# A change to a kernel

A Trainium2 kernel in raw Bass. Each change is traced through the code before it is run; then its result is given, and at the end why.

## The inputs

From the reference program:

~~~python
D_MODEL = 1024
BATCH = 1
SEQ = 256
DEPTH = 1
RET_HEADS = 4
RET_V_DIM = D_MODEL // 2 // RET_HEADS
RET_QK_DIM = RET_V_DIM // 2
RET_CHUNK = 128
ATT_HEAD_DIM = 64
ATT_HEADS = D_MODEL // 2 // ATT_HEAD_DIM
DILATED_CONFIGS = ((128, 1), (512, 4), (2048, 16))
N_EXPERTS = 16
EC_CAPACITY_FACTOR = 2
D_FF_EXPERT = 2048
RET_QK_W = RET_HEADS * RET_QK_DIM
RET_V_W = RET_HEADS * RET_V_DIM
ATT_W = ATT_HEADS * ATT_HEAD_DIM
MIX_WIDTH = RET_V_W + ATT_W
IN_PROJ_WIDTH = 2 * RET_QK_W + 2 * RET_V_W + 3 * ATT_W
RMS_EPS = 1e-6
GN_EPS = 1e-5
MASK_VALUE = -1e30
DEPTH_2 = 2
P_DIM = 256
D_FF = 2816
ML_HEADS = 4
ML_QK_DIM = 64
ML_V_DIM = 128
ML_CHUNK = 64
SW_Q_HEADS = 8
SW_KV_HEADS = 2
SW_HEAD_DIM = 64
WINDOW = 128
REL_BUCKETS = 32
REL_MAX_DIST = 128
EPS = 1e-6
ML_QK_W = ML_HEADS * ML_QK_DIM
ML_V_W = ML_HEADS * ML_V_DIM
SW_Q_W = SW_Q_HEADS * SW_HEAD_DIM
SW_KV_W = SW_KV_HEADS * SW_HEAD_DIM
_drawn_inputs = setup_inputs
def setup_inputs(seed=0):
    out = dict(first_inputs(seed))
    for name, value in second_inputs(seed + 1).items():
        if name != "x":
            out[name + "_2"] = value
    return out
def setup_inputs(seed=0):
    import zlib
    import numpy as np
    out = dict(_drawn_inputs(seed))
    spreads = {}
    factors = {'g_pre_mix': 3.146,
     'g_post_ffn': 8.0,
     'b_igate_2': 200.0,
     'ml_out_norm_2': 3.366,
     'q_norm_2': 8.0,
     'k_norm_2': 8.0,
     'sinks_2': 198.662,
     'ple_norm_2': 52.507,
     'rel_bias_2': 2.764,
     'ffn2_norm_2': 3.596}
    for name, (base, spread) in spreads.items():
        noise = np.random.default_rng([zlib.crc32(name.encode()), seed]).standard_normal(out[name].shape)
        drawn = base * np.exp(spread * noise) if base else spread * noise
        out[name] = __import__('jax').numpy.asarray(drawn.astype(out[name].dtype))
    for name, factor in factors.items():
        out[name] = (out[name] * factor).astype(out[name].dtype)
    return out
~~~

## The kernel

This version passes the check below. Parts that the changes do not touch are left out, as marked.

~~~python
import numpy as np
import concourse.bass as bass
from concourse import mybir
from contextlib import ExitStack
F32 = mybir.dt.float32
ROUNDED = mybir.dt.float32r
ALU = mybir.AluOpType
ACT = mybir.ActivationFunctionType
AX = mybir.AxisListType
P = 128
D = 1024
TOK = 256
NT = TOK // P
KT = D // P
# ... lines 15 to 17 left out
NE, CAP, FE = 16, 32, 2048
GROUP = 4
NQ = NE // GROUP
# ... lines 21 to 26 left out
R = 6
SLOT = 2048
ADA_WIDTH = 4 * 512
ADA_SLOTS = 6 * D // ADA_WIDTH * KT
WIN_PIECES = 6
# ... lines 32 to 41 stand in the diff
FFN_SLOTS = 3 * FFN_STEPS
FFN_PAIRS = FFN_STEPS // 2
FFN_UNITS = 3 * FFN_SUBS
UNIT = 1024
UNIT_BUFFERS = 4
# ... lines 47 to 50 left out
OFF_Z = OFF_FFN1 + FFN_SLOTS
OFF_WA = OFF_Z + 2 * len(Z_PIECES)
OFF_WB = OFF_WA + 2
OFF_WO = OFF_WB + 2
OFF_FFN2 = OFF_WO + 4
# ... lines 56 to 62 stand in the diff
CONST_AT, _n = {}, 0
for _name, _width in CONST_PARTS:
    CONST_AT[_name] = (_n, _width)
    _n += _width
# ... lines 67 to 72 stand in the diff
for _name, _width in PAR_PARTS:
    PAR_AT[_name] = (_n, _width)
    _n += _width
NPAR = _n
NORMS = ("ffn1", "mix", "ffn2", "ple")
# ... lines 78 to 81 left out
def split_turn(name, l):
    return turned_turn(name, l) - turned_turn("ffn1", 0)
# ... lines 84 to 88 left out
def turned_turn(name, l=0):
    first, layer = ("pre", "y", "moe"), ("ffn1", "mix", "mixed", "ffn2", "ple")
    if name in first:
        return first.index(name)
    return l * len(layer) + (len(first) + layer.index(name))
# ... lines 94 to 100 left out
class InOrder:
# ... lines 102 to 107 left out
    def wait_ge(self, signal, value):
        self.settle()
        self.program.wait_ge(signal, value)
    def run(self, instruction, *args, **kwargs):
        self.settle()
        self.open = True
        return instruction(*args, **kwargs)
# ... lines 115 to 119 left out
def build(nc, a, const, skew, out):
    ctx = ExitStack()
    with ctx:
        S = Signals(nc, ctx)
        def sb(name, shape):
            return ctx.enter_context(nc.sbuf_tensor(name, shape, F32))
# ... lines 126 to 133 stand in the diff
        hn = sb("hn", [P, NT, D])
        hT = sb("hT", [P, KT, TOK])
        zeros = sb("zeros", [P, TOK])
        halves = sb("halves", [P, 24])
        eps_rms = sb("eps_rms", [P, 24])
        eps_group = sb("eps_group", [P, 8])
        spare = sb("spare", [P, 4])
        ms = sb("ms", [P, NT])
        ms_post = sb("ms_post", [P, NT])
        head_ms = sb("head_ms", [P, 8])
        head_mean = sb("head_mean", [P, 8])
        cur = sb("cur", [P, NPAR])
# ... lines 146 to 152 stand in the diff
                self.at = at
            def take(self, *dims):
                n = int(np.prod(dims))
                v = arena[:, self.at:self.at + n]
                self.at += n
                assert self.at <= ARENA, self.at
                if len(dims) == 2:
                    v = v.rearrange("p (a b) -> p a b", a=dims[0])
                elif len(dims) == 3:
                    v = v.rearrange("p (a b c) -> p a b c", a=dims[0], b=dims[1])
                return v
        def con(name, a_=None):
            at, n = CONST_AT[name]
            v = cst[:, at:at + n]
            return v.rearrange("p (a b) -> p a b", a=a_) if a_ else v
        def p_(name):
            at, n = PAR_AT[name]
            return cur[:, at:at + n]
        ident = con("ident")
        def slot(pos, *dims):
# ... lines 173 to 178 stand in the diff
        g_pre, g_post, g_pre_f, g_post_f = (wide[:, i, :] for i in range(4))
        small = first.take(64)
        c_col, c_tanh, silu_c = small[:, 0:8], small[:, 8:16], small[:, 16:24]
        lgt, lg_m, lg_a, lg = small[:, 24:32], small[:, 32:40], small[:, 40:48], small[:, 48:56]
        bucket = Region(first.at).take(3 * P)
# ... lines 184 to 187 left out
        ada_rows = [hn[:, 0, 0:512]] + [hT[:, 2 * i:2 * i + 2, :].rearrange("p k n -> p (k n)") for i in (1, 2)]
# ... lines 189 to 196 left out
        att_stat = first.take(3, ATT_H, NT)
        decay = arena[:, 0:RET_H * NT * TOK].rearrange("p (h n) -> p h n", h=RET_H)
        rg_tanh = qkT.rearrange("p a n -> p (a n)").rearrange("p (t n) -> p t n", t=NT)
        rel = scores[:, 0:2, :]
        ln_count, dist = cur[:, 0:NT * TOK], p_rows.rearrange("p t n -> p (t n)")
# ... lines 202 to 207 stand in the diff
        aff = router.take(NT, NE)
        place = router.take(NT, NE)
        rt_stat = router.take(3, NT)
        top8 = router.take(8)
        affT = router.take(TOK)
        chosen = router.take(TOK)
        count = router.take(TOK)
        e_act = router.take(512)
        assert router.at <= 5 * D
        gate_f = mod[:, 5, :]
        e_tanh = onehot[:, 0, :, :].rearrange("p e c -> p (e c)")
        e_hid = onehot[:, 1, :, :].rearrange("p e c -> p (e c)")
# ... lines 220 to 226 stand in the diff
        lay = Region(0)
        gates = lay.take(8, TOK)
        mqkT = lay.take(4, TOK)
        mva = lay.take(NT, ML_H, ML_DV + 1)
# ... lines 231 to 234 left out
        sqT = hn[:, 0, :].rearrange("p (a n) -> p a n", a=4)
# ... lines 236 to 255 left out
        def unit(part, u, *dims):
            n = int(np.prod(dims)) if dims else UNIT
            v = units[:, part, u % UNIT_BUFFERS, 0:n]
            return v.rearrange("p (k n) -> p k n", k=dims[0]) if len(dims) == 2 else v
        def half_slot(u, width):
            n = 2 * width if width < D else D
            return slot(POS_LAYER + u // 2, 2 * n)[:, (u % 2) * n:(u % 2 + 1) * n], n
        block = ctx.enter_context(nc.Block())
        FILLS = LAYER_SLOTS // R
        @block.sync
        def _(sp):
# ... lines 267 to 272 stand in the diff
                dst = slot(pos, *src.shape[1:])
                sp.dma_start(dst, src).then_inc(S[f"slot{pos % R}_full"], 16)
            w_ada = a["w_ada"][0].rearrange("(p k) n -> p k n", k=KT)
            w_in = a["w_in"][0].rearrange("(p k) n -> p k n", k=KT)
            w_out = a["w_out"][0].rearrange("(p k) n -> p k n", k=KT)
            def columns(pos, w, col, width):
                for half in range(2):
                    fill(pos + half, w[:, 4 * half:4 * half + 4, col:col + width])
            def ada_fill(i):
                fill(pos_ada(i), w_ada[:, i % KT, ADA_WIDTH * (i // KT):ADA_WIDTH * (i // KT + 1)])
            for i in range(KT):
                ada_fill(i)
            for j in range(WIN_PIECES):
                columns(pos_win(j), w_in, 512 * j, 512)
                for i in range(KT + 3 * j, min(KT + 3 * j + 3, ADA_SLOTS)):
# ... lines 288 to 304 stand in the diff
                    def step(i, at, before):
                        for part in range(2):
                            fill(at + part, wi_l[:, :, bass.ds(i * FFN_STEP + part * DFF, FFN_STEP)], before)
                        fill(at + 2, a[wo][l, bass.ds(i * FFN_STEP, FFN_STEP), :].rearrange(
                            "(u p) n -> p u n", u=2), before)
                    with sp.Fori(0, FFN_PAIRS) as b:
                        for i in range(2):
                            step(b * 2 + i, pos + 3 * i, l * LAYER_SLOTS + b * R)
                    step(FFN_STEPS - 1, pos + 3 * (FFN_STEPS - 1), l * LAYER_SLOTS)
                def rows_of(w, pos, k):
# ... lines 315 to 325 left out
                rows_of("w_out_2", POS_LAYER + OFF_WO, KT)
                ffn(POS_LAYER + OFF_FFN2, "ffn2_wi_2", "ffn2_wo_2")
                rows_of("w_ple_gate_2", POS_LAYER + OFF_PLE, KT)
            sp.wait_ge(S["x_layer"], NT * (LAYERS + 1))
            sp.dma_start(out[0].rearrange("(t p) d -> p t d", p=P), x[:, :, :]).then_inc(S["stored"], 16)
            sp.wait_ge(S["stored"], 16)
        @block.gpsimd
        def _(pool):
            nc.gpsimd.memset(zeros[:, :], 0.0).then_inc(S["zeros"], 1)
            nc.gpsimd.memset(halves[:, :], -0.5).then_inc(S["halves"], 1)
            nc.gpsimd.memset(eps_rms[:, :], 1e-6).then_inc(S["halves"], 1)
# ... lines 337 to 343 stand in the diff
                nc.gpsimd.tensor_tensor(src, src, eps[:, 0:n], ALU.add)
                nc.gpsimd.drain()
                nc.gpsimd.tensor_tensor(src, src, halves[:, 0:n], ALU.pow).then_inc(S[signal], 1)
            def row_root(name, l=0):
                into = ms_post if name in ("post", "last") else ms
# ... lines 349 to 352 left out
            row_root("post")
            row_root("moe")
# ... lines 355 to 362 left out
        used = lambda pos: pos
        @block.scalar
        def _(program):
# ... lines 366 to 378 left out
            def square_sums(rows, into, need, values, scale=1.0 / 32):
                for t in range(NT):
                    act.wait_ge(S[need], values[t])
                    last = activation(hn[:, t, :], rows(t), ACT.Square, scale=scale,
                                        accum_out=into[:, t:t + 1])
                last.then_inc(S["mean_squares"], 1)
            def two_banks(b):
                return PS[:, b:b + 2, :].rearrange("p b n -> p (b n)")
# ... lines 387 to 390 left out
            activation(mod[:, 0, :], two_banks(0), ACT.Copy).then_inc(S["ada_copied"], 1)
            act.wait_ge(S["relb_masked"], 1)
            program.dma_start(relb[0:BUCKETS, :], a["rel_bias_2"]).then_inc(S["relb_full"], 16)
            for name, dst in (("bucket", bucket), ("rel_pos", rel[:, 0, :]), ("rel_neg", rel[:, 1, :]),
                              ("dist", dist), ("ln_count", ln_count)):
                at, n = CONST_AT[name]
                program.dma_start(dst, const[:, at:at + n]).then_inc(S[name + "_full"], 16)
            for i, name in enumerate(("g_post_mix", "g_pre_ffn", "g_post_ffn")):
                program.dma_start(wide[:, i + 1, :], row(a[name][0])).then_inc(S["gains_full"], 16)
            def ada_copy(h):
                act.wait_ge(S["ada"], h + 2)
                activation(mod[:, 2 + h // 2, 512 * (h % 2):512 * (h % 2) + 512], PS[:, 6 + h % 2, :],
                           ACT.Copy).then_inc(S["ada_copied"], 1)
            def plain_hT(name, base):
                for b in (0, 2):
                    act.wait_ge(S["turned"], 4 * turned_turn(name) + b + 1)
                    activation(hT[:, 2 * b:2 * b + 2, :], PS[:, base + b, :], ACT.Copy).then_inc(S["hT"], 1)
# ... lines 408 to 413 left out
            activation(rep, PS[:, 0:8, 0:3 * P], ACT.Copy).then_inc(S["rep_copied"], 1)
# ... lines 415 to 419 left out
            for j, dst in ((0, qkT), (2, rg), (4, akT)):
                act.wait_ge(S["slot_used"], used(pos_win(j) + 2))
                activation(dst.rearrange("p a n -> p (a n)"), two_banks(2 * (j % 3)), ACT.Copy).then_inc(
# ... lines 423 to 437 left out
            def att_copy(h):
# ... lines 439 to 441 left out
                activation(scores[:, 2 + h % 2, :], PS[:, h % 2, :], ACT.Copy).then_inc(S["att_pT"], 1)
# ... lines 443 to 448 left out
            plain_hT("y", 4)
            square_sums(lambda t: two_banks(2 * t), ms_post, "slot_used",
                        (used(POS_WOUT + 4),) * 2)
            act.wait_ge(S["x_mid"], 1)
# ... lines 453 to 459 stand in the diff
                last = activation(aff[:, t, :], PS[:, 0, NE * t:NE * t + NE], ACT.Exp,
                                    bias=rt_stat[:, 0, t:t + 1], accum_out=rt_stat[:, 1, t:t + 1])
            last.then_inc(S["aff_exp"], 1)
            for k in range(0, KT, 2):
# ... lines 464 to 484 stand in the diff
                S["band_full"], 16)
            def split_hi(u, weights, slot_pos, first_use, base, fills):
                if u >= UNIT_BUFFERS:
                    act.wait_ge(S["unit_used"], base + (u - UNIT_BUFFERS + 1))
                if first_use:
                    act.wait_ge(S[f"slot{slot_pos % R}_full"], fills + 16 * (slot_pos // R + 1))
                activation(unit(0, u, *weights.shape[1:]), weights, ACT.Copy).then_inc(S["unit_hi"], 1)
            def halves_hi(us, width, base, fills):
                for u in us:
                    split_hi(u, half_slot(u, width)[0], POS_LAYER + u // 2, u % 2 == 0, base, fills)
            def gate_up_hi(off, c, base, fills):
# ... lines 496 to 501 left out
            def norm(name, need, values, l, also=lambda: None):
# ... lines 503 to 505 left out
                activation(hn[:, 0, :], x[:, 0, :], ACT.Copy, scale=ms[:, 0:1]).then_inc(S["hn"], 1)
            def norm_T_hi(name, l):
                for b in range(4):
                    act.wait_ge(S["turned"], 4 * turned_turn(name, l) + (b + 1))
# ... lines 510 to 528 left out
            for l in act.loop(LAYERS):
                before = l * LAYER_UNITS
# ... lines 531 to 540 left out
                for name, src in (("b_i", "b_igate_2"), ("b_f", "b_fgate_2")):
                    program.dma_start(p_(name)[0:ML_H, :], a[src][l].rearrange("(h o) -> h o", o=1)).then_inc(
# ... lines 543 to 545 left out
                for name, src in (("q_gain", "q_norm_2"), ("k_gain", "k_norm_2"), ("sink", "sinks_2")):
                    program.dma_start(p_(name), row(a[src][l])).then_inc(S["par_full"], 16)
# ... lines 548 to 554 left out
                def piece_done(j):
                    act.wait_ge(S["unit_used"], before + 2 * (OFF_Z + 2 * j + 2))
# ... lines 557 to 561 left out
                activation(mqkT, PS[:, 0:4, 0:TOK], ACT.Copy).then_inc(S["mqkT"], 1)
# ... lines 563 to 566 left out
                activation(sq[:, :, 0:384], PS[:, 4:6, 0:384], ACT.Copy).then_inc(S["sq_copied"], 1)
# ... lines 568 to 573 left out
                activation(mo.rearrange("p t n -> p (t n)"), two_banks(4), ACT.Tanh, scale=0.5).then_inc(
                    S["mo"], 1)
                act.wait_ge(S["tq"], l + 1)
                activation(sqT.rearrange("p a n -> p (a n)"), two_banks(6), ACT.Copy).then_inc(S["sqT"], 1)
# ... lines 578 to 587 left out
                def sw_copy(h):
# ... lines 589 to 591 left out
                    activation(sw_pT[:, h % 2, :], PS[:, 1, 0:3 * P], ACT.Copy).then_inc(S["sw_pT"], 1)
# ... lines 593 to 617 left out
                activation(hT_split[:, 0, 4:8, :].rearrange("p k n -> p (k n)"), two_banks(2), ACT.Copy).then_inc(
                    S["hT_b_hi"], 1)
                act.wait_ge(S["tr_a"], l + 1)
                activation(hT_split[:, 0, 0:4, :].rearrange("p k n -> p (k n)"), two_banks(0), ACT.Copy).then_inc(
# ... lines 622 to 634 left out
                activation(pT, PS[:, 0, :].rearrange("p (j n) -> p j n", j=2), ACT.Copy).then_inc(S["pT"], 1)
                norm_T_hi("ple", l)
                halves_hi(stage_units(OFF_PLE, 4, 4), D, before, layer_fills)
                act.wait_ge(S["unit_used"], before + LAYER_UNITS)
                for t in range(NT):
                    activation(ga[:, t, :], two_banks(2 * t), ACT.Tanh, scale=0.5).then_inc(S["ple_tanh"], 1)
        @block.vector
        def _(program):
            V = nc.vector
            dve = InOrder(V, program)
            tt = lambda *args, **kwargs: dve.run(V.tensor_tensor, *args, **kwargs)
            ts = lambda *args, **kwargs: dve.run(V.tensor_scalar, *args, **kwargs)
            stt = lambda *args, **kwargs: dve.run(V.scalar_tensor_tensor, *args, **kwargs)
            def wide_of(v, n):
                return v.unsqueeze(len(v.shape)).to_broadcast(list(v.shape) + [n])
# ... lines 650 to 654 left out
            ts(c_wide, wide_of(silu_c, 32), 0.5, None, ALU.mult).then_inc(S["c_wide"], 1)
            dve.wait_ge(S["decay_full"], 32)
            ts(lg_m, lgt, 0.0, None, ALU.min)
            stt(lg_a, lg_m, -2.0, lgt, ALU.mult, ALU.add).then_inc(S["lg_abs"], 1)
            def ada_row(chunk, bias):
                dve.wait_ge(S["slot_used"], used(pos_ada(KT * (chunk + 1) - 1) + 1))
                tt(ada_rows[chunk], PS[:, (7, 6, 7)[chunk], :], bias, ALU.add).then_inc(S["ada_row"], 1)
# ... lines 662 to 674 left out
            last.then_inc(S["hn"], NT)
            def plain_hT(name, base):
                for b in (1, 3):
                    dve.wait_ge(S["turned"], 4 * turned_turn(name) + b + 1)
# ... lines 679 to 691 left out
            for j, dst in ((1, rv), (3, aqT), (5, av)):
                dve.wait_ge(S["slot_used"], used(pos_win(j) + 2))
# ... lines 694 to 713 left out
            tt(yc, ret_out, wide_of(by_head(head_mean[:, :]), RET_DV), ALU.add).then_inc(S["gn_read"], 1)
            stt(heads(hn[:, :, HALF:D], RET_H), yc, 1.0 / RET_DV, yc, ALU.mult, ALU.mult)
            dve.run(V.reduce_sum, by_head(head_ms[:, :]), heads(hn[:, :, HALF:D], RET_H), AX.X).then_inc(S["var_ret"], 1)
# ... lines 717 to 721 left out
            for h in range(ATT_H):
# ... lines 723 to 728 left out
                stt(s_h, PS[:, 4 + h % 2, :].rearrange("p (t n) -> p t n", t=NT), DH ** -0.5, att_bias,
                    ALU.mult, ALU.add)
                dve.run(V.tensor_reduce, att_stat[:, 0, h, :], s_h, AX.X, ALU.max, negate=True).then_inc(S["att_scores"], 1)
            dve.wait_ge(S["att_p"], ATT_H)
            dve.run(V.reciprocal, att_stat[:, 2, :, :], att_stat[:, 1, :, :])
            dve.wait_ge(S["att_av"], ATT_H)
            tt(heads(hn[:, :, HALF:D], ATT_H), heads(PS[:, 2:4, :], ATT_H),
               wide_of(att_stat[:, 2, :, :].rearrange("p h t -> p t h"), DH), ALU.mult).then_inc(S["hn"], NT)
            plain_hT("y", 4)
            dve.wait_ge(S["ada_copied"], 1 + ATT_H)
            dve.wait_ge(S["gains_full"], 48)
# ... lines 740 to 753 stand in the diff
            for t in range(NT):
# ... lines 755 to 760 stand in the diff
            dve.wait_ge(S["aff_exp"], 1)
            dve.run(V.reciprocal, rt_stat[:, 2, :], rt_stat[:, 1, :])
            tt(aff, aff, wide_of(rt_stat[:, 2, :], NE), ALU.mult).then_inc(S["aff"], 1)
            dve.wait_ge(S["affT_ps"], 1)
            dve.run(V.tensor_copy, affT[0:NE, :], PS[0:NE, 1, 0:TOK])
            for i in range(CAP // 8):
                dve.run(V.max, top8[0:NE, :], affT[0:NE, :])
                dve.run(V.match_replace, affT[0:NE, :], top8[0:NE, :], affT[0:NE, :], -1.0)
            ts(chosen[0:NE, :], affT[0:NE, :], -1.0, None, ALU.is_equal)
            dve.run(V.tensor_tensor_scan, count[0:NE, :], chosen[0:NE, :], zeros[0:NE, :], 0.0, ALU.add, ALU.add)
            tt(count[0:NE, :], count[0:NE, :], chosen[0:NE, :], ALU.mult)
            ts(affT[0:NE, :], count[0:NE, :], 1.0, None, ALU.subtract).then_inc(S["place_rows"], 1)
# ... lines 773 to 798 stand in the diff
            def norm_T_rest(name, l):
                for b in range(4):
                    dve.wait_ge(S["hT_hi"], 4 * split_turn(name, l) + (b + 1))
                    for k in (2 * b, 2 * b + 1):
                        last = stt(hT_split[:, 1, k, :], PS[:, 4 + b, (k % 2) * TOK:(k % 2) * TOK + TOK],
                                   1.0 if name == "mixed" else p_(name)[:, k:k + 1],
                                   hT_split[:, 0, k, :].bitcast(F32), ALU.mult, ALU.subtract)
                    last.then_inc(S["hT"], 1)
            def split_rest(u, weights, base):
                dve.wait_ge(S["unit_hi"], base + (u + 1))
                dims = weights.shape[1:]
                tt(unit(1, u, *dims), weights, unit(0, u, *dims).bitcast(F32), ALU.subtract).then_inc(
# ... lines 811 to 819 left out
            def ffn_hidden(off, hidden, base):
                def sub(c, hidden, base):
# ... lines 822 to 826 left out
                    tt(hid_split[:, 1, c % 2, :], act_, hid_split[:, 0, c % 2, :].bitcast(F32),
                       ALU.subtract).then_inc(S["f_hid"], 1)
# ... lines 829 to 838 left out
            def add_rows(scale, signal):
                for t in range(NT):
                    stt(x[:, t, :], PS[:, 2 * t:2 * t + 2, :].rearrange("p b n -> p (b n)"), scale, x[:, t, :],
                        ALU.mult, ALU.add).then_inc(S[signal], 1)
            for l in dve.loop(LAYERS):
                before = l * LAYER_UNITS
# ... lines 845 to 853 left out
                def used_to(off):
                    dve.wait_ge(S["unit_used"], before + 2 * off)
# ... lines 856 to 866 left out
                ts(G(1), PS[0:ML_H, 7, 0:TOK], p_("b_f")[0:ML_H, :], None, ALU.add).then_inc(S["gate_f"], 1)
                ts(G(2), G(1), 0.0, None, ALU.min)
                stt(G(3), G(2), -2.0, G(1), ALU.mult, ALU.add).then_inc(S["f_abs"], 1)
# ... lines 870 to 873 left out
                dve.run(V.tensor_copy, sv, PS[:, 0:2, 2 * P:3 * P]).then_inc(S["sk_copied"], 1)
# ... lines 875 to 880 left out
                tt(G(2), G(6), G(1), ALU.add).then_inc(S["scan"], 1)
# ... lines 882 to 888 left out
                dve.run(V.reduce_sum, qk_ms[:, 16:20], tmp_k, AX.X).then_inc(S["ms_qk"], 1)
                piece_rest(4)
                used_to(OFF_Z + 8)
                dve.run(V.tensor_copy, mva[:, :, :, 0:ML_DV], heads(PS[:, 2:4, :], ML_H)).then_inc(S["mva"], 1)
# ... lines 893 to 902 left out
                dve.run(V.tensor_copy, skT.rearrange("p g n -> p (g n)"), PS[:, 1, :]).then_inc(S["skT"], 1)
                dve.wait_ge(S["ml_cols_ps"], l + 1)
                dve.run(V.tensor_copy, ml_cols[:, 0, :, :], PS[:, 0, 0:8].rearrange("p (t h) -> p t h", t=NT)).then_inc(
# ... lines 906 to 922 left out
                tt(sw_stat[:, 2, :, :], sw_stat[:, 0, :, :], wide_of(p_("sink"), NT), ALU.add).then_inc(
# ... lines 924 to 935 left out
                tt(heads(hn[:, :, HALF:D], SW_H), heads(PS[:, 6:8, :], SW_H),
                   wide_of(sw_stat[:, 3, :, :].rearrange("p h t -> p t h"), DH), ALU.mult).then_inc(S["h_b"], 1)
                for h in range(ML_H):
                    dve.wait_ge(S["ml_exp"], l * ML_H + h + 1)
                    dve.wait_ge(S["ml_s"], l * ML_H + h + 1)
                    stt(ml_w[:, h, :], ml_w[:, h, :], 64 ** -0.5, PS[:, h, :], ALU.mult, ALU.mult).then_inc(
# ... lines 942 to 959 left out
                dve.run(V.reduce_sum, by_head(head_ms[:, :]), heads(sq, ML_H), AX.X).then_inc(S["ms_ha"], 1)
# ... lines 961 to 965 left out
                tt(hn[:, :, 0:HALF], hn[:, :, 0:HALF], mo, ALU.mult).then_inc(S["h_a"], 1)
                for half, name, bank in ((1, "hT_b", 2), (0, "hT_a", 0)):
                    dve.wait_ge(S[name + "_hi"], l + 1)
                    part = hT_split[:, :, 4 * half:4 * half + 4, :].rearrange("p i k n -> p i (k n)")
                    tt(part[:, 1, :], PS[:, bank:bank + 2, :].rearrange("p b n -> p (b n)"),
                       part[:, 0, :].bitcast(F32), ALU.subtract).then_inc(S[name], 1)
# ... lines 972 to 980 left out
                for t in range(NT):
                    stt(gb[:, t, :], gb[:, t, :], 1.0, PS[:, 2 * t:2 * t + 2, :].rearrange("p b n -> p (b n)"),
                        ALU.add, ALU.mult)
                    stt(hn[:, t, :], ga[:, t, :], 0.5, gb[:, t, :], ALU.mult, ALU.add).then_inc(S["hn"], 1)
# ... lines 985 to 1006 left out
                for t in range(NT):
                    stt(x[:, t, :], ga[:, t, :], 0.5, x[:, t, :], ALU.mult, ALU.add).then_inc(S["x_layer"], 1)
        @block.tensor
        def _(pe):
            mm = nc.tensor.matmul
            def full(pos, fills=0):
                pe.wait_ge(S[f"slot{pos % R}_full"], fills + 16 * (pos // R + 1))
            def transpose_rows(name, base, l=0, also=None):
                pe.wait_ge(S["hn"], NT * (turned_turn(name, l) + 1))
# ... lines 1016 to 1023 left out
            def rows_product(pos, slots, per_slot, banks, fills, lhs, signal=True):
                n_k = slots * per_slot
                for s in range(slots):
# ... lines 1027 to 1034 left out
                    last.then_inc(S["slot_used"], 1)
            hT_tile = lambda k, t: hT[:, k, t * P:(t + 1) * P]
            pe.wait_ge(S["c_wide"], 1)
            def ada_product(i):
                chunk, k = i // KT, i % KT
                full(pos_ada(i))
                for g in range(4):
                    last = mm(PS[32 * g:32 * g + 32, (7, 6, 7)[chunk], :], c_wide[:, k, :],
                              slot(pos_ada(i), SLOT)[:, 512 * g:512 * g + 512], start=(k == 0), stop=(k == KT - 1),
                              tile_position=(0, 32 * g))
                last.then_inc(S["slot_used"], 1)
# ... lines 1046 to 1056 left out
            pe.wait_ge(S["hT"], 4 * (turned_turn("pre") + 1))
# ... lines 1058 to 1064 left out
            for j in range(WIN_PIECES):
                pos = pos_win(j)
# ... lines 1067 to 1080 left out
                last.then_inc(S["slot_used"], 2)
# ... lines 1082 to 1138 left out
            pe.wait_ge(S["hT"], 4 * (turned_turn("y") + 1))
            rows_product(POS_WOUT, 4, 2, 0, 0, hT_tile)
            transpose_rows("moe", 4)
            pe.wait_ge(S["hT"], 4 * (turned_turn("moe") + 1))
            pe.wait_ge(S["router_full"], 16)
            for t in range(NT):
                for k in range(KT):
                    last = mm(PS[:, 0, t * NE:(t + 1) * NE], hT_tile(k, t), w_router[:, k, :], start=(k == 0),
                              stop=(k == KT - 1))
            last.then_inc(S["logits"], 1)
            pe.wait_ge(S["aff"], 1)
            for t in range(NT):
                last = nc.tensor.transpose(PS[0:NE, 1, t * P:(t + 1) * P], aff[:, t, :], ident)
            last.then_inc(S["affT_ps"], 1)
            pe.wait_ge(S["place_rows"], 1)
            for t in range(NT):
# ... lines 1155 to 1188 stand in the diff
                        if s == 0:
# ... lines 1190 to 1216 stand in the diff
                    passes = [mm(out, lhs[i], rhs[j], start=start and i + j == 0, stop=stop and i == 1, **flags)
                              for i, j in ((0, 0), (0, 1), (1, 0))]
                    return passes[0], passes[-1]
                def take(u):
                    pe.wait_ge(S["unit_split"], l * LAYER_UNITS + (u + 1))
                def halves_product(us, first_k, n_k, width, outs, turn=None):
                    per_unit = half_slot(0, width)[1] // width
                    for n, u in enumerate(us):
                        take(u)
                        for kk in range(per_unit):
# ... lines 1227 to 1230 left out
                            for m, (out_, lhs, rhs) in enumerate(outs(w, k)):
                                first, last = split_mm(out_, lhs, rhs, start=(k == 0), stop=(k == n_k - 1))
                                if u % 2 == 1 and kk + m == 0:
                                    first.then_inc(S["slot_used"], 1)
# ... lines 1235 to 1242 left out
                def ffn(off, hidden, base, turn):
                    for b in range(4):
                        mm(PS[:, b, 0:2], zeros[0:1, 0:P], zeros[0:1, 0:2], start=True, stop=False,
                           skip_group_check=True)
                    def up(c, base, turn=None):
                        for part in range(2):
                            n = 2 * off + gate_unit(c) + part
                            pe.wait_ge(S["unit_split"], base + (n + 1))
                            for k in range(KT):
# ... lines 1252 to 1257 left out
                                if k == 0 and c % 2 == 1:
                                    first.then_inc(S["slot_used"], 1)
                            last.then_inc(S["unit_used"], 1)
                    def down(c, hidden, base):
# ... lines 1262 to 1264 left out
                        for t in range(NT):
                            for half in range(2):
# ... lines 1267 to 1271 left out
                                if t + half == 0 and c % 2 == 1:
                                    first.then_inc(S["slot_used"], 1)
# ... lines 1274 to 1302 left out
                pe.wait_ge(S["gate_f"], l + 1)
# ... lines 1304 to 1325 left out
                def sw_s_(h):
# ... lines 1327 to 1329 left out
                    mm(PS[:, 0, TOK:3 * P], q_h[:, 0:P], k_h[:, 0:P], start=True, stop=True).then_inc(
                        S["sw_sc"], 1)
                def sw_av(h):
# ... lines 1333 to 1337 left out
                    mm(PS[:, 7, h * DH:(h + 1) * DH], sw_pT[:, h % 2, P:TOK], v(1), start=False, stop=True).then_inc(
# ... lines 1339 to 1383 left out
                def branch_T(lo, bank, signal):
# ... lines 1385 to 1389 left out
                    last.then_inc(S[signal], 1)
# ... lines 1391 to 1451 left out
def kernel(**inputs):
# ... lines 1453 to 1456 left out
    for name in _INS:
        v = np.ascontiguousarray(inputs[name])
        arrays[f"in_{name}"] = v
        args[name] = nc.dram_tensor(f"in_{name}", v.shape, mybir.dt.from_np(v.dtype), kind="ExternalInput").ap()
# ... lines 1461 to 1467 left out
~~~

## The check

Each version is built for the chip and then run in the instruction-level simulator with its race detector on. The run must end, and the outputs must be finite and agree with the reference within bounds. A version can fail by a data race, a semaphore race, a deadlock, NaN or inf, wrong values, a read of memory that it has not written, or a refusal by the build. The simulator fills memory that was never written with NaN and refuses most reads of bytes that still belong to an earlier tile.

## Change 1, to the kernel above

~~~diff
--- before.py
+++ after.py
@@ -32,10 +32,12 @@
 pos_win = lambda j: KT + 5 * j
 pos_ada = lambda i: i if i < KT else pos_win((i - KT) // 3) + 2 + (i - KT) % 3
 POS_WOUT = pos_ada(ADA_SLOTS - 1) + 1
-POS_MOE = POS_WOUT + 4
-EXPERT_SLOTS = 24
+POS_LAYER = POS_WOUT + 4
+BIG = 6
+BIG_SLOT = 2 * SLOT
+EXPERT_SLOTS = 12
 GROUP_SLOTS = GROUP * EXPERT_SLOTS
-POS_LAYER = POS_MOE + NE * EXPERT_SLOTS
+MOE_SLOTS = NE * EXPERT_SLOTS
 FFN_STEP = 256
 FFN_STEPS = DFF // FFN_STEP
 FFN_SUBS = 2 * FFN_STEPS
@@ -56,7 +58,7 @@
 OFF_PLE = OFF_FFN2 + FFN_SLOTS
 LAYER_SLOTS = OFF_PLE + 4
 LAYER_UNITS = 2 * LAYER_SLOTS
-assert LAYER_UNITS % UNIT_BUFFERS == 0 and LAYER_SLOTS % R == 0 and GROUP_SLOTS % R == 0 and 2 * 3 == R and FFN_STEPS % 2 == 1
+assert LAYER_UNITS % UNIT_BUFFERS == 0 and LAYER_SLOTS % R == 0 and GROUP_SLOTS % BIG == 0 and MOE_SLOTS % BIG == 0 and 2 * 3 == R and FFN_STEPS % 2 == 1
 CONST_PARTS = [("ident", P), ("causal", NT * TOK), ("cap_iota", CAP), ("minus_row", ML_H * P),
                ("rel_pos", NT * TOK), ("rel_neg", NT * TOK), ("ln_count", NT * TOK),
                ("dist", NT * TOK), ("bucket", 3 * P)]
@@ -67,6 +69,8 @@
 NCONST = _n
 NKEPT = CONST_AT["rel_pos"][0]
 ARENA = 14488
+ONEHOT_AT = KT * NE + NQ * TOK
+HN_SPLIT_AT = 6 * D + KT * NE * CAP
 PAR_PARTS = [("ffn1", KT), ("mix", KT), ("ffn2", KT), ("ple", KT), ("b_i", 1), ("b_f", 1),
              ("ml_gain", ML_H * ML_DV), ("q_gain", DH), ("k_gain", DH), ("sink", SW_H)]
 PAR_AT, _n = {}, 0
@@ -126,8 +130,10 @@
         def sb_rounded(name, shape):
             return ctx.enter_context(nc.sbuf_tensor(name, shape, ROUNDED))
         ring = sb("ring", [P, R, SLOT])
-        units = sb_rounded("units", [P, 2, UNIT_BUFFERS, UNIT])
-        hT_split = sb_rounded("hT_split", [P, 2, KT, TOK])
+        shared_at = nc.sbuf_base
+        moe_ring = sb("moe_ring", [P, 3, BIG_SLOT])
+        units = nc.alloc_sbuf_tensor_at("units", [P, 2, UNIT_BUFFERS, UNIT], ROUNDED, offset=shared_at)
+        hT_split = nc.alloc_sbuf_tensor_at("hT_split", [P, 2, KT, TOK], ROUNDED, offset=shared_at + 8 * UNIT_BUFFERS * UNIT)
         hid_split = sb_rounded("hid_split", [P, 2, 2, TOK])
         cst = sb("cst", [P, NKEPT])
         x = sb("x", [P, NT, D])
@@ -146,7 +152,10 @@
         relb = sb("relb", [BUCKETS + 1, SW_H])
         wide = sb("wide", [P, 4, D])
         p_rows = sb("p_rows", [P, NT, TOK])
+        arena_at = nc.sbuf_base
         arena = sb("arena", [P, ARENA])
+        hn_split = nc.alloc_sbuf_tensor_at("hn_split", [P, 2, NT, D], ROUNDED, offset=arena_at + 4 * HN_SPLIT_AT)
+        onehot_rounded = nc.alloc_sbuf_tensor_at("onehot_rounded", [P, NT, NE, CAP], ROUNDED, offset=arena_at + 4 * ONEHOT_AT)
         PS = ctx.enter_context(nc.psum_tensor("PS", [P, 8, 512], F32))
         class Region:
             def __init__(self, at):
@@ -173,6 +182,15 @@
             n = int(np.prod(dims))
             v = ring[:, pos % R, 0:n]
             return v.rearrange("p (a b) -> p a b", a=dims[0]) if len(dims) == 2 else v
+        def ring_pair(m):
+            return (POS_LAYER + 2 * (m - 3)) % R
+        def big(i, *dims):
+            m = i % BIG
+            if m < 3:
+                v = moe_ring[:, m, :]
+            else:
+                v = ring[:, ring_pair(m):ring_pair(m) + 2, :].rearrange("p a n -> p (a n)")
+            return v.rearrange("p (a b) -> p a b", a=dims[0])
         first = Region(0)
         mod = first.take(6, D)
         moe_start = 5 * D
@@ -202,6 +220,7 @@
         router = Region(0)
         w_router = router.take(KT, NE)
         GT = router.take(NQ, TOK)
+        assert router.at == ONEHOT_AT
         onehot = router.take(NT, NE * CAP).rearrange("p t (e c) -> p t e c", e=NE)
         gated = router.take(NT, NE * CAP).rearrange("p t (e c) -> p t e c", e=NE)
         xe = router.take(KT, CAP)
@@ -220,7 +239,9 @@
         e_hT = gated[:, 0, :, :].rearrange("p e c -> p (e c)").rearrange("p (s n) -> p s n", s=4)
         moe = Region(6 * D)
         xeT = moe.take(KT, NE * CAP)
-        Y = moe.take(NQ, D)
+        assert moe.at == HN_SPLIT_AT
+        Y = moe.take(D)
+        GT_group = moe.take(TOK)
         ffn = Region(0)
         f_tanh = ffn.take(2, TOK)
         f_act = ffn.take(2, TOK)
@@ -267,6 +288,8 @@
             def fill(pos, src, before=0):
                 if pos >= R:
                     sp.wait_ge(S["slot_used"], before + (pos - R + 1))
+                if POS_LAYER <= pos < POS_LAYER + R:
+                    sp.wait_ge(S["big_used"], BIG + MOE_SLOTS - 2 + (pos - POS_LAYER) // 2)
                 n = 1
                 for s in src.shape[1:]:
                     n *= s
@@ -288,17 +311,21 @@
                     ada_fill(i)
             for i in range(4):
                 fill(POS_WOUT + i, w_out[:, 2 * i:2 * i + 2, :])
+            def big_fill(i, src, before):
+                if 3 <= i < BIG:
+                    sp.wait_ge(S["slot_used"], POS_LAYER - R + 2 * (i - 3) + 2)
+                sp.wait_ge(S["big_used"], before + (i + 1))
+                sp.dma_start(big(i, *src.shape[1:]), src).then_inc(S[f"big{i % BIG}_full"], 16)
             with sp.Fori(0, NQ) as q:
                 for r in range(GROUP):
-                    pos = POS_MOE + r * EXPERT_SLOTS
-                    for w, at in (("w_gate_e", 0), ("w_up_e", KT)):
+                    at = r * EXPERT_SLOTS
+                    for part, w in enumerate(("w_gate_e", "w_up_e")):
                         rows = a[w][0, q * GROUP + r].rearrange("(p k) n -> p k n", k=KT)
-                        for k in range(KT):
-                            fill(pos + at + k, rows[:, k, :], q * GROUP_SLOTS)
+                        for i in range(KT // 2):
+                            big_fill(at + part * (KT // 2) + i, rows[:, 2 * i:2 * i + 2, :], q * GROUP_SLOTS)
                     rows = a["w_down_e"][0, q * GROUP + r].rearrange("(j p s) n -> p j s n", j=4, s=4)
                     for j in range(4):
-                        for s in range(2):
-                            fill(pos + 2 * KT + 2 * j + s, rows[:, j, 2 * s:2 * s + 2, :], q * GROUP_SLOTS)
+                        big_fill(at + KT + j, rows[:, j, :, :], q * GROUP_SLOTS)
             with sp.Fori(0, LAYERS) as l:
                 def ffn(pos, wi, wo):
                     wi_l = a[wi][l].rearrange("(p k) n -> p k n", k=KT)
@@ -337,7 +364,8 @@
             nc.gpsimd.memset(eps_group[:, :], 1e-5).then_inc(S["halves"], 1)
             nc.gpsimd.memset(relb[:, :], MASKED).then_inc(S["relb_masked"], 1)
             nc.gpsimd.memset(spare[:, 0:1], 0.0).then_inc(S["xe_free"], 1)
-            nc.gpsimd.memset(spare[:, 1:2], 0.0).then_inc(S["y_copied"], 1)
+            nc.gpsimd.memset(spare[:, 1:2], 0.0).then_inc(S["combined"], 1)
+            nc.gpsimd.memset(spare[:, 2:3], 0.0).then_inc(S["big_used"], BIG)
             def inverse_root(need, turn, src, eps, signal):
                 pool.wait_ge(S[need], turn)
                 n = src.shape[1]
@@ -453,7 +481,10 @@
             program.dma_start(w_router, a["w_router"][0].rearrange("(p k) e -> p k e", k=KT)).then_inc(
                 S["router_full"], 16)
             square_sums(lambda t: x[:, t, :], ms, "x_mid", (1, 2))
+            act.wait_ge(S["hn"], NT * (turned_turn("moe") + 1))
+            activation(hn_split[:, 0, 0, :], hn[:, 0, :], ACT.Copy).then_inc(S["hn_hi"], 1)
             plain_hT("moe", 4)
+            activation(hn_split[:, 0, 1, :], hn[:, 1, :], ACT.Copy).then_inc(S["hn_hi"], 1)
             act.wait_ge(S["logits"], 1)
             act.wait_ge(S["logits_max"], 1)
             for t in range(NT):
@@ -464,21 +495,22 @@
                 act.wait_ge(S["gathered"], k + 1)
                 activation(xeT[:, k, :], PS[:, k, :], ACT.Copy).then_inc(S["xeT"], 1)
             act.wait_ge(S["GT_ps"], 1)
-            activation(GT.rearrange("p q n -> p (q n)"), two_banks(0), ACT.Copy).then_inc(S["GT"], 1)
+            activation(GT.rearrange("p q n -> p (q n)"), two_banks(4), ACT.Copy).then_inc(S["GT"], 1)
             for q in act.loop(NQ):
                 for r in range(GROUP):
-                    pos = POS_MOE + r * EXPERT_SLOTS
-                    before = q * GROUP_SLOTS
-                    act.wait_ge(S["slot_used"], before + used(pos + KT))
+                    before = BIG + q * GROUP_SLOTS + r * EXPERT_SLOTS
+                    act.wait_ge(S["big_used"], before + KT // 2)
                     activation(e_tanh, PS[:, 2, :], ACT.Tanh, scale=0.5).then_inc(S["e_tanh"], 1)
                     act.wait_ge(S["e_tr"], q * GROUP + r + 1)
                     activation(e_hT.rearrange("p s n -> p (s n)"), PS[:, 4, :], ACT.Copy).then_inc(S["e_hT"], 1)
-                    act.wait_ge(S["slot_used"], before + used(pos + EXPERT_SLOTS))
+                    act.wait_ge(S["big_used"], before + EXPERT_SLOTS)
+                    if r == 0:
+                        act.wait_ge(S["combined"], q + 1)
                     for g in range(4):
-                        last = activation(Y[32 * r:32 * r + 32, bass.ds(q, 1), 256 * g:256 * g + 256],
+                        last = activation(Y[32 * r:32 * r + 32, 256 * g:256 * g + 256],
                                             PS[32 * g:32 * g + 32, 5, 0:256], ACT.Copy)
                     last.then_inc(S["y_copied"], 1)
-            square_sums(lambda t: two_banks(2 * t), ms_post, "combined", (1, 1))
+            square_sums(lambda t: two_banks(6 * t), ms_post, "combined", (1 + NQ, 1 + NQ))
             act.wait_ge(S["x_layer"], NT)
             act.wait_ge(S["skew_written"], 16)
             program.dma_start(band, bass.AP(skew.tensor, P, [[3 * P - 1, P], [3 * P * P, SW_H], [1, TOK]])).then_inc(
@@ -740,14 +772,14 @@
             tt(mod[:, 2, :], mod[:, 2, :], g_post, ALU.mult)
             stt(mod[:, 4, :], mod[:, 4, :], 1.0, g_pre_f, ALU.add, ALU.mult)
             tt(mod[:, 5, :], mod[:, 5, :], g_post_f, ALU.mult)
-            def add_normed(gate, signal, name):
+            def add_normed(gate, signal, name, apart):
                 dve.wait_ge(S["row_roots"], norm_turn(name))
                 for t in range(NT):
-                    stt(hn[:, t, :], PS[:, 2 * t:2 * t + 2, :].rearrange("p b n -> p (b n)"), ms_post[:, t:t + 1],
+                    stt(hn[:, t, :], PS[:, apart * t:apart * t + 2, :].rearrange("p b n -> p (b n)"), ms_post[:, t:t + 1],
                         gate, ALU.mult, ALU.mult)
                 for t in range(NT):
                     tt(x[:, t, :], x[:, t, :], hn[:, t, :], ALU.add).then_inc(S[signal], 1)
-            add_normed(mod[:, 2, :], "x_mid", "post")
+            add_normed(mod[:, 2, :], "x_mid", "post", 2)
             dve.wait_ge(S["row_roots"], norm_turn("moe"))
             for t in range(NT):
                 stt(hn[:, t, :], x[:, t, :], ms[:, t:t + 1], mod[:, 4, :], ALU.mult, ALU.mult)
@@ -755,6 +787,10 @@
                 last = tt(hn[:, t, :], hn[:, t, :], mod[:, 3, :], ALU.add)
             last.then_inc(S["hn"], NT)
             plain_hT("moe", 4)
+            for t in range(NT):
+                dve.wait_ge(S["hn_hi"], t + 1)
+                last = tt(hn_split[:, 1, t, :], hn[:, t, :], hn_split[:, 0, t, :].bitcast(F32), ALU.subtract)
+            last.then_inc(S["hn_split"], 1)
             dve.wait_ge(S["logits"], 1)
             dve.run(V.tensor_reduce, rt_stat[:, 0, :], PS[:, 0, 0:NT * NE].rearrange("p (t e) -> p t e", t=NT), AX.X, ALU.max,
                             negate=True).then_inc(S["logits_max"], 1)
@@ -773,26 +809,29 @@
             dve.wait_ge(S["place_ps"], 1)
             dve.run(V.tensor_copy, place.rearrange("p t e -> p (t e)"), PS[:, 2, 0:NT * NE])
             for t in range(NT):
-                tt(onehot[:, t, :, :], con("cap_iota").unsqueeze(1).to_broadcast([P, NE, CAP]),
+                tt(onehot_rounded[:, t, :, :], con("cap_iota").unsqueeze(1).to_broadcast([P, NE, CAP]),
                    wide_of(place[:, t, :], CAP), ALU.is_equal)
             for t in range(NT):
-                last = tt(gated[:, t, :, :], onehot[:, t, :, :], wide_of(aff[:, t, :], CAP), ALU.mult)
+                last = tt(gated[:, t, :, :], onehot_rounded[:, t, :, :].bitcast(F32), wide_of(aff[:, t, :], CAP), ALU.mult)
             last.then_inc(S["onehot"], 1)
             for k in range(1, KT, 2):
                 dve.wait_ge(S["gathered"], k + 1)
                 dve.run(V.tensor_copy, xeT[:, k, :], PS[:, k, :]).then_inc(S["xeT"], 1)
             dve.wait_ge(S["xeT"], KT)
+            dve.wait_ge(S["GT"], 1)
             for q in dve.loop(NQ):
+                dve.wait_ge(S["combined"], q + 1)
+                dve.run(V.tensor_copy, GT_group, GT[:, bass.ds(q, 1), :].rearrange("p q n -> p (q n)")).then_inc(
+                    S["GT_group"], 1)
                 for r in range(GROUP):
                     e = q * GROUP + r
-                    pos = POS_MOE + r * EXPERT_SLOTS
                     dve.wait_ge(S["xe_free"], e + 1)
                     dve.run(V.tensor_copy, xe, xeT[:, :, bass.ds(e * CAP, CAP)]).then_inc(S["xe"], 1)
                     dve.wait_ge(S["e_tanh"], e + 1)
                     stt(e_act, e_tanh, 1.0, PS[:, 2, :], ALU.add, ALU.mult)
-                    dve.wait_ge(S["slot_used"], q * GROUP_SLOTS + used(pos + 2 * KT))
+                    dve.wait_ge(S["big_used"], BIG + q * GROUP_SLOTS + r * EXPERT_SLOTS + KT)
                     stt(e_hid, e_act, 0.5, PS[:, 3, :], ALU.mult, ALU.mult).then_inc(S["e_hid"], 1)
-            add_normed(gate_f, "x_layer", "last")
+            add_normed(gate_f, "x_layer", "last", 6)
             def norm(name, l):
                 dve.wait_ge(S["row_roots"], norm_turn(name, l))
                 ts(hn[:, 1, :], x[:, 1, :], ms[:, 1:2], None, ALU.mult).then_inc(S["hn"], 1)
@@ -1155,34 +1194,44 @@
                 last = nc.tensor.transpose(PS[:, 2, t * NE:(t + 1) * NE], affT[0:NE, t * P:(t + 1) * P],
                                            ident[0:NE, 0:NE])
             last.then_inc(S["place_ps"], 1)
+            pe.wait_ge(S["hn_split"], 1)
             pe.wait_ge(S["onehot"], 1)
             for k in range(KT):
                 for t in range(NT):
-                    last = mm(PS[:, k, :], hn[:, t, k:D:KT], onehot[:, t, :, :].rearrange("p e c -> p (e c)"),
-                              start=(t == 0), stop=(t == NT - 1))
+                    for i in range(2):
+                        last = mm(PS[:, k, :], hn_split[:, i, t, k:D:KT],
+                                  onehot_rounded[:, t, :, :].rearrange("p e c -> p (e c)"),
+                                  start=(t + i == 0), stop=(t + i == NT))
                 last.then_inc(S["gathered"], 1)
             pe.wait_ge(S["xeT"], KT)
             for q in range(NQ):
                 for t in range(NT):
                     last = nc.tensor.transpose(
-                        PS[:, q // 2, (q % 2) * TOK + t * P:(q % 2) * TOK + (t + 1) * P],
+                        PS[:, 4 + q // 2, (q % 2) * TOK + t * P:(q % 2) * TOK + (t + 1) * P],
                         gated[:, t, GROUP * q:GROUP * q + GROUP, :].rearrange("p e c -> p (e c)"), ident)
             last.then_inc(S["GT_ps"], 1)
+            for bank in (0, 1, 6, 7):
+                mm(PS[:, bank, 0:2], zeros[0:1, 0:P], zeros[0:1, 0:2], start=True, stop=False, skip_group_check=True)
             with pe.Fori(0, NQ) as q:
-                fills = q * (GROUP_SLOTS // R * 16)
+                fills = q * (GROUP_SLOTS // BIG * 16)
+                def arrived(i):
+                    pe.wait_ge(S[f"big{i % BIG}_full"], fills + 16 * (i // BIG + 1))
                 for r in range(GROUP):
                     e = q * GROUP + r
-                    pos = POS_MOE + r * EXPERT_SLOTS
                     pe.wait_ge(S["xe"], e + 1)
                     for part in range(2):
-                        for k in range(KT):
-                            at = pos + part * KT + k
-                            full(at, fills)
-                            for g in range(4):
-                                last = mm(PS[32 * g:32 * g + 32, 2 + part, :], xe[:, k, :],
-                                          slot(at, SLOT)[:, 512 * g:512 * g + 512],
-                                          start=(k == 0), stop=(k == KT - 1), tile_position=(0, 32 * g))
-                            last.then_inc(S["slot_used"], 1)
+                        for i in range(KT // 2):
+                            at = r * EXPERT_SLOTS + part * (KT // 2) + i
+                            arrived(at)
+                            for kk in range(2):
+                                k = 2 * i + kk
+                                for g in range(4):
+                                    last = mm(PS[32 * g:32 * g + 32, 2 + part, :], xe[:, k, :],
+                                              big(at, 2, SLOT)[:, kk, 512 * g:512 * g + 512],
+                                              start=(k == 0), stop=(k == KT - 1), tile_position=(0, 32 * g))
+                            last.then_inc(S["big_used"], 1)
+                    if r == 0:
+                        pe.wait_ge(S["GT"], 1)
                     pe.wait_ge(S["e_hid"], e + 1)
                     for s in range(4):
                         last = nc.tensor.transpose(PS[:, 4, s * P:(s + 1) * P], e_hid[:, s:512:4], ident)
@@ -1190,27 +1239,25 @@
                             last.then_inc(S["xe_free"], 1)
                     last.then_inc(S["e_tr"], 1)
                     pe.wait_ge(S["e_hT"], e + 1)
-                    pe.wait_ge(S["y_copied"], e + 1)
+                    if r > 0:
+                        pe.wait_ge(S["y_copied"], e)
                     for j in range(4):
+                        at = r * EXPERT_SLOTS + KT + j
+                        arrived(at)
                         for s in range(4):
-                            at = pos + 2 * KT + 2 * j + s // 2
-                            if s % 2 == 0:
-                                full(at, fills)
                             for g in range(4):
                                 last = mm(PS[32 * g:32 * g + 32, 5, 0:256], e_hT[:, s, 32 * j:32 * j + 32],
-                                          slot(at, 2, D)[:, s % 2, 256 * g:256 * g + 256],
+                                          big(at, 4, D)[:, s, 256 * g:256 * g + 256],
                                           start=(j == 0 and s == 0), stop=(j == 3 and s == 3),
                                           tile_position=(0, 32 * g))
-                            if s % 2 == 1:
-                                last.then_inc(S["slot_used"], 1)
-            pe.wait_ge(S["GT"], 1)
-            pe.wait_ge(S["y_copied"], NE + 1)
-            for t in range(NT):
-                for n in range(2):
-                    for q in range(NQ):
-                        last = mm(PS[:, 2 * t + n, :], GT[:, q, t * P:(t + 1) * P], Y[:, q, 512 * n:512 * n + 512],
-                                  start=(q == 0), stop=(q == NQ - 1))
-            last.then_inc(S["combined"], 1)
+                        last.then_inc(S["big_used"], 1)
+                pe.wait_ge(S["GT_group"], q + 1)
+                pe.wait_ge(S["y_copied"], (q + 1) * GROUP)
+                for t in range(NT):
+                    for n in range(2):
+                        last = mm(PS[:, 6 * t + n, :], GT_group[:, t * P:(t + 1) * P], Y[:, 512 * n:512 * n + 512],
+                                  start=False, stop=False, skip_group_check=True)
+                last.then_inc(S["combined"], 1)
             with pe.Fori(0, LAYERS) as l:
                 layer_fills = l * (LAYER_SLOTS // R * 16)
                 def split_mm(out, lhs, rhs, start, stop, **flags):
~~~

### Trace

1. The hunks, in order.
- Constants: `POS_LAYER` moves up, `BIG` = 6, `EXPERT_SLOTS` = 12, `MOE_SLOTS` = 192, `ONEHOT_AT`, `HN_SPLIT_AT`.
- `moe_ring` shares bytes with `units` and `hT_split`; `hn_split` and `onehot_rounded` (float32r) lie over `arena`.
- `ring_pair`, `big`: six large slots, three of them pairs of `ring` slots.
- `Y` shrinks to D columns; `GT_group` is new.
- SP: a `big_used` wait in `fill`; `big_fill` with `big{m}_full`.
- Pool: seeds `combined` with 1 and `big_used` with 6; `y_copied` loses its seed.
- ACT: `hn_split` high parts (`hn_hi`), GT from banks 4-5, `big_used` and `combined` waits, sums from banks 0-1 and 6-7.
- DVE: `apart`, low parts (`hn_split`), `onehot_rounded`, `GT_group` copy.
- PE: split gather, GT transposes to banks 4-5, zero matmuls, `arrived`, a combine per group.

2. Positions. `ADA_SLOTS` = 24, `pos_ada(23)` = 33 + 2 = 35, `POS_WOUT` = 36, `POS_LAYER` = 40. `slot{m}_full` and `slot_used` no longer move in the expert phase, so `16 * (pos // R + 1)` still counts fills: position 40 is the seventh fill of slot 4 (4, 10, ..., 40), value 112.

3. Can `big_fill` overwrite live `ring` slots? `ring_pair` gives 4, 0, 2 for m = 3, 4, 5. Slots 4-5 last held positions 34-35, slots 0-1 held 36-37, slots 2-3 held 38-39. The wait `POS_LAYER - R + 2 * (i - 3) + 2` is 36, 38, 40, exactly those consumptions. Slots m < 3 have no earlier user.

4. Reuse of large slots. Global fill n waits `big_used >= n + 1`. The use of fill n − 6 brings the count to 6 + (n − 6) + 1 = n + 1. Fills 0-5 pass on the seed; n = 6 needs 7; n = 191 needs 192. PE increments 4 + 4 + 4 times per expert, ending at 198. No PE increment precedes the seed, since every fill waits at least 1. `arrived`: 48 / 6 = 8 fills per slot per trip, `fills` = 128q; q = 3, i = 47 waits 384 + 128 = 512 = 32 fills. Each slot has its own semaphore with one DMA in flight.

5. Handing `ring` back. Fills 189, 190, 191 are m = 3, 4, 5 and finish at counts 196, 197, 198. `BIG + MOE_SLOTS - 2 + (pos - POS_LAYER) // 2` is 196 for 40-41 (slots 4-5), 197 for 42-43, 198 for 44-45. The pairs match.

6. Shapes. Gate and up sources are [128, 2, 2048], down is [128, 4, 1024], both 4096 words. PE reads `[:, kk, 512 * g:...]` with k = 2i + kk and `[:, s, 256 * g:...]` of fill j, the same rows as before.

7. Shared SBUF. `moe_ring` is 49152 bytes; `units` is 32768 and `hT_split` 16384 at offset 32768, so space does not grow. ACT enters its layer loop after `combined >= 5`, DVE after `add_normed(gate_f, ...)`; both follow PE's last read of `moe_ring`. `split_hi` and `split_rest` write `units` under its own name before `take(u)`. The high part of `hT_split` is written partly in lines left out.

8. Arena aliases. `ONEHOT_AT` = 128 + 1024 = 1152 and `HN_SPLIT_AT` = 6144 + 4096 = 10240, so both asserts hold. `hn_split` ends at 14336 of 14488, the range old `Y` held. It is now written earlier, after `hn >= 6`, which follows the attention, `w_out` and `x_mid` chain. The phase-one layout of that range is left out. `Y` (10240-11264) and `GT_group` (11264-11520) overlay `hn_split`. Could they hit the gather's reads? DVE writes `GT_group` after `dve.wait_ge(S["xeT"], KT)`; ACT writes `Y` after `big_used >= 18`, raised by matmuls that follow the gather. The Trainium skill, "TensorE: Matmul & The Clock Gate", states that matmuls end in program order. `e_tanh` and `e_hid` overwrite `onehot_rounded` behind the same chain and are read under the name that wrote them. Words 11520-14336 stay last written as `hn_split`; the layer layout over them is left out.

9. Split gather. ACT copies both tiles after `hn >= 6`, which one `then_inc(S["hn"], NT)` reaches. DVE waits `hn_hi` 1 and 2; PE waits `hn_split` and `onehot`. ACT's second copy stands behind `plain_hT`, which needs only `turned`, so no cycle forms. `start` holds at (0, 0), `stop` at t + i = 2, only (1, 1). Both operands are float32r and were written as float32r by ACT or DVE. One-hot values are exact, and high plus low restores `hn`. For a float32r stationary operand with step 8, the Trainium skill does not say; this point stays open.

10. Banks 4-5. The GT transposes and the zero matmuls follow `pe.wait_ge(S["xeT"], KT)`, so all eight banks are drained. While ACT copies banks 4-5, PE writes 0, 1, 6, 7, 2, 3. The first transpose into bank 4 stands behind `if r == 0: pe.wait_ge(S["GT"], 1)`, and bank 5 comes later still. DVE's read of `GT` has its own wait.

11. Accumulation. The Trainium skill, "PSUM — Partial Sum Buffer", states that a starting matmul clears the bits of the whole bank on the quadrants it writes, and that later ones overwrite where clear and add where set. The zero matmuls span 128 partitions, columns 0:2. Group 0 adds onto zero there and overwrites elsewhere; groups 1-3 add. `6 * t + n` gives 0, 1, 6, 7, and nothing else in the loop writes them. `two_banks(6 * t)` and `apart` = 6 read the same banks.

12. `y_copied` without a seed counts finished experts. Expert 1 waits 1, expert 5 waits 5, expert 15 waits 15. For r = 0 the removed wait is replaced by the previous trip's `(q + 1) * GROUP`: expert 4 follows a wait for 4. Bank 5 is free each time.

13. `combined`. It stands at q + 1 once q groups are combined. ACT's first `Y` write and DVE's `GT_group` copy of trip q wait q + 1, after PE's reads of trip q − 1. PE's first increment needs `GT_group >= 1`, which needs the seed, so value 1 has one source. The final wait 5 is reached after q = 3. Trip q's combine needs only `GT_group` q + 1 and `y_copied`, neither of which depends on it.

14. Expert waits. ACT reads bank 2 at `before + 4`, DVE reads bank 3 at `+ 8`, ACT reads bank 5 at `+ 12`: 10, 14, 18 for expert 0 and 190, 194, 198 for expert 15. The next expert's bank 2 write waits `xe`, which DVE issues after its `e_hid`. Layer transposes into banks 4-7 wait `hn`, whose DVE increment follows `add_normed`.

15. Weighing. Every counted wait matches its increments, and the printed lines show no certain fault. The open points are a refusal of the strided float32r operand or of ten more semaphores, then a read of stale `hn_split` bytes in unseen layer code. The riskiest new access is the expert fill into paired `ring` slots, closed by `sp.wait_ge(S["slot_used"], POS_LAYER - R + 2 * (i - 3) + 2)` and, on return, by the `big_used` wait in `fill`. The version is expected to pass.

Verdict before the run: it passes the check (chance of passing: 70 in 100).

### Result

The version passed the check. It also gave the right result on a Trainium2 chip.

## Why change 1 passed

A near version read memory that it had not written, or went out of bounds:

~~~text
RuntimeError: Attempt to read data for sbuf tensor arena (id: 28) accessed memory that's potentially conflicting with
  - onehot_rounded_52 (line 158, 
~~~

From that version to this one:

~~~diff
--- before.py
+++ after.py
@@ -813,5 +813,5 @@
                    wide_of(place[:, t, :], CAP), ALU.is_equal)
             for t in range(NT):
-                last = tt(gated[:, t, :, :], onehot[:, t, :, :], wide_of(aff[:, t, :], CAP), ALU.mult)
+                last = tt(gated[:, t, :, :], onehot_rounded[:, t, :, :].bitcast(F32), wide_of(aff[:, t, :], CAP), ALU.mult)
             last.then_inc(S["onehot"], 1)
             for k in range(1, KT, 2):
~~~

The most fragile place is the aliasing in `arena`. `onehot_rounded` lies at `offset=arena_at + 4 * ONEHOT_AT`, word 128 + 1024 = 1152, on the same bytes as `onehot`, which `assert router.at == ONEHOT_AT` pins. The change makes DVE write the one-hot as `tt(onehot_rounded[:, t, :, :], ...)`, so those bytes now belong to `onehot_rounded`.

The deciding rule comes from the check and the message: the simulator refuses most reads through one tensor of bytes that another tensor holds. The near version kept `tt(gated[:, t, :, :], onehot[:, t, :, :], ...)`, a read through `arena`. Its message names that pair of tensors, `arena` against `onehot_rounded_52`, and this operand is the only difference between the versions. The passing line reads `onehot_rounded[:, t, :, :].bitcast(F32)`, under the name that wrote it.

The name `onehot` survives in `e_tanh` and `e_hid`. Both are protected because `activation(e_tanh, ...)` and `stt(e_hid, ...)` write them through `arena` before any read.

Both operands name the same addresses on the same engine, so the near version would likely compute the same values on a chip; that is not run.

The trace in hindsight. Steps 8 and 9 carried the name-by-name check of the aliases, and steps 3 to 5 and 11 to 13 the counts, which recompute as written. The trace never quoted the `gated` read through `onehot_rounded[...].bitcast(F32)`, the line the near version lacked; of the accesses to the bytes of `onehot_rounded`, step 8 covered only the `e_tanh` and `e_hid` overlay. Steps 7 and 8 rested partly on left-out lines. The result settles the strided float32r operand of step 9, the ten added semaphores, and the stale `hn_split` words 11520-14336: the build accepted both, no read was refused, and the chip run gave the right result.

To carry over. When a change places a second tensor over existing bytes with `alloc_sbuf_tensor_at` and moves a write to the new name, list every read of the old name and check that each either moved too, with a `bitcast` where the dtype differs, or follows a fresh write under the old name.
